# A change to a kernel

A Trainium2 kernel in raw Bass. Each change is traced through the code before it is run; then its result is given, and at the end why.

## The inputs

From the reference program:

~~~python
D_MODEL = 1024
BATCH = 1
SEQ = 256
DEPTH = 2
N_EVEN = (DEPTH + 1) // 2
N_ODD = DEPTH // 2
N_Q_HEADS = 8
N_KV_HEADS = 2
HEAD_DIM = 64
Q_GROUP = N_Q_HEADS // N_KV_HEADS
WINDOW = 128
ATTN_BLOCK = 128
ALIBI_MAX = 8.0
CONV_WIDTH_B = D_MODEL // 2
CONV_GROUPS_B = 8
CONV_K_B = 3
Q_DIM = N_Q_HEADS * HEAD_DIM
KV_DIM = N_KV_HEADS * HEAD_DIM
EVEN_IN = Q_DIM + 2 * KV_DIM + 3 * CONV_WIDTH_B
EVEN_MIX = Q_DIM + CONV_WIDTH_B
EVEN_SPLITS = (Q_DIM, Q_DIM + KV_DIM, Q_DIM + 2 * KV_DIM, Q_DIM + 2 * KV_DIM + CONV_WIDTH_B, Q_DIM + 2 * KV_DIM + 2 * CONV_WIDTH_B)
LRU_WIDTH = D_MODEL
LRU_HEADS = 8
LRU_HEAD_DIM = LRU_WIDTH // LRU_HEADS
CONV_K_C = 4
LRU_C = 8.0
D_FF = (D_MODEL * 7) // 2
N_EXPERTS = 8
TOP_K = 2
MOE_BLOCK = 128
NORM_EPS = 1e-6
NEG_INF = -1e30
MIX_WIDTH = D_MODEL
FOX_HEADS = MIX_WIDTH // (4 * HEAD_DIM)
MOBA_HEADS = MIX_WIDTH // (4 * HEAD_DIM)
RWKV_HEADS = MIX_WIDTH // (2 * HEAD_DIM)
FOX_WIDTH = FOX_HEADS * HEAD_DIM
RWKV_DECAY_LORA = 64
def setup_inputs(seed=0):
    out = dict(first_inputs(seed))
    for name, value in second_inputs(seed + 1).items():
        if name != "x":
            out[name + "_2"] = value
    return out
def setup_inputs(seed=0):
    import zlib
    import numpy as np
    out = dict(_drawn_inputs(seed))
    spreads = {}
    factors = {'hy_q_gain': 6.197,
     'hy_k_gain': 3.004,
     'rg_gate_a_b': 6.388,
     'rg_gate_x_b': 8.0,
     'ffn1_norm_2': 4.118,
     'mix_norm_2': 2.913,
     'fox_q_gain_2': 8.0,
     'fox_k_gain_2': 8.0,
     'moba_q_gain_2': 8.0,
     'moba_k_gain_2': 8.0,
     'rwkv_k_k_2': 7.026,
     'rwkv_ln_w_2': 6.002,
     'rwkv_ln_b_2': 5.882,
     'xattn_norm_2': 8.0,
     'xattn_mem_norm_2': 8.0,
     'xattn_q_gain_2': 8.0,
     'xattn_k_gain_2': 8.0,
     'ffn2_norm_2': 5.72}
    for name, (base, spread) in spreads.items():
        noise = np.random.default_rng([zlib.crc32(name.encode()), seed]).standard_normal(out[name].shape)
        drawn = base * np.exp(spread * noise) if base else spread * noise
        out[name] = __import__('jax').numpy.asarray(drawn.astype(out[name].dtype))
    for name, factor in factors.items():
        out[name] = (out[name] * factor).astype(out[name].dtype)
    return out
~~~

## The kernel

This version passes the check below. Parts that the changes do not touch are left out, as marked.

~~~python
from contextlib import ExitStack, contextmanager
import concourse.bass as bass
from concourse import mybir
F32 = mybir.dt.float32
FR = mybir.dt.float32r
I32 = mybir.dt.int32
U32 = mybir.dt.uint32
ALU = mybir.AluOpType
ACT = mybir.ActivationFunctionType
AX = mybir.AxisListType
P = 128
D = 1024
DC = D // P
S = 256
TT = S // P
HALF = 512
# ... lines 17 to 20 left out
NSLOT = 6
# ... lines 22 to 27 left out
HD = 64
RW = 64
NRW = S // RW
LEVELS = (1, 2, 4, 8, 16, 32)
# ... lines 32 to 34 left out
        self.eng, self.sem = eng, sem
# ... lines 36 to 42 left out
        for i, per in self.loops:
# ... lines 44 to 46 left out
    def next(self, name, count=1):
        self.n[name] = self.n.get(name, 0) + count
        return self.now(name)
# ... lines 50 to 65 left out
        self.at, self.used = 0, set()
    def next(self):
        s = self.at % NSLOT
        self.at += 1
        return s
def pair_of(kind, mine, j, first=False, end=False):
# ... lines 72 to 77 left out
    out, at = [], 0
# ... lines 79 to 92 left out
RW0 = FOX_IN + MOBA_IN
MIX0_LOADS = [(0, CH), (CH, CH), (2 * CH, P, 2, 2), (2 * CH + P, P)] + [(k * CH, CH) for k in range(3, 9)]
MIX1_LOADS = [(k * CH, CH) for k in (4, 5, 6, 7, 0, 1, 2, 3)]
# ... lines 96 to 101 stand in the diff
def two_deep(up):
    return lambda k: (up + k % 2, LOW + k % 2)
def mix2_at(k):
# ... lines 105 to 109 left out
N_DOUBLE = D_FF // HALF
LOWS_BEFORE = len(MIX0_LOADS) + 3 * (D_FF // CH) + len(MIX1_LOADS)
LOW_USES_BEFORE = 3 * (D_FF // CH)
SEMAPHORES = (
    "x_loaded", "out_stored",
    "hT_psum_act", "hT_psum_dve", "proj_psum", "out_psum", "scores_psum", "probsT_psum", "attn_psum",
# ... lines 116 to 132 left out
) + tuple(f"slot{s}_{what}" for s in range(NSLOT) for what in ("full", "free"))
PASS_SEMAPHORES = ("gate_up_psum", "hidden_ready", "silu_ready", "dve_done", "hi_ready", "lo_ready", "lo_used") + tuple(
    f"slot{s}_raw" for s in range(NSLOT))
ROW_DMAS, ROW_DMAS2 = 8 + 4, 25
def build(nc, A, out):
    ctx = ExitStack()
    def sb(name, shape, dt=F32):
        return ctx.enter_context(nc.sbuf_tensor(name, shape, dt))
    with ctx:
        sem = {name: ctx.enter_context(nc.semaphore(name)) for name in SEMAPHORES + PASS_SEMAPHORES}
        sem_over = sem | {name: ctx.enter_context(nc.semaphore(name + "_over")) for name in PASS_SEMAPHORES}
        banks = ctx.enter_context(nc.psum_tensor("banks", [P, 8, HALF], F32))
        gu = [banks[:, i, :] for i in range(2)]
        tr = [banks[:, 2 + i, :] for i in range(2)]
# ... lines 147 to 152 stand in the diff
        with nc.sbuf_tensor("hT_up", [P, DC, S], FR) as hT_up:
            pass
        hT = sb("hT", [P, DC, S])
        mixT = sb("mixT", [P, DC, S])
# ... lines 157 to 167 left out
        ident = sb("ident", [P, P])
# ... lines 169 to 175 left out
        lvl = sb("lvl", [P, 2, len(LEVELS), RW], mybir.dt.uint8)
# ... lines 177 to 183 left out
        epsc = sb("epsc", [P, 4])
# ... lines 185 to 201 left out
        took = sb("took", [P, 24])
# ... lines 203 to 206 left out
        with (nc.sbuf_tensor("w_up", [P, NSLOT, DC * CH], FR) as w_up,
              nc.sbuf_tensor("w_low", [P, NLOW, DC * CH], FR) as w_low,
# ... lines 209 to 211 left out
        def region(at, *shape, dt=None):
            n = 1
            for k in shape:
                n *= k
            v = arena[:, at:at + n]
            if dt is not None:
                v = v.bitcast(dt)
            if len(shape) == 2:
                return v.rearrange("p (a b) -> p a b", a=shape[0])
            if len(shape) == 3:
                return v.rearrange("p (a b c) -> p a b c", a=shape[0], b=shape[1])
            if len(shape) == 4:
                return v.rearrange("p (a b c d) -> p a b c d", a=shape[0], b=shape[1], c=shape[2])
            return v
# ... lines 226 to 235 left out
        g_r, g_i, g_t = region(6176, DC, S), region(8224, DC, S), region(10272, DC, S)
        g_m = region(12320, DC, S)
        mflat = mixT[:, :, :].rearrange("p c s -> p (c s)")
# ... lines 239 to 241 left out
        zr, fsc, sqm = region(6144, 15, S + 1), region(10000, 6, S), region(11536, 2, 2, S)
        lora_w, lw, ra = region(12560, 3, HALF), region(14336, 4, S), region(15360, 4, S)
        q2 = xn[:, :, :].rearrange("p t d -> p (t d)").rearrange("p (c s) -> p c s", s=S)
        v2 = [sg, moba_v]
        zd, kk = mixT[:, 2:6, :], region(10000, 4, S)
        inv_q, inv_k = (a.rearrange("p a b c -> p (a b c)") for a in (hot[:, :, :, :], route[:, 1:2, :, :]))
        sdec = route[:, 0, :, :].rearrange("p a b -> p (a b)").rearrange("p (c n) -> p c n", n=NRW)
        cw, ew, ei = lw, region(5120, 4, S), region(12560, 4, S)
# ... lines 250 to 255 stand in the diff
        Xb = region(17408, 4, S)
        MQ, St = region(18432, 3, 4, 2, HD), region(21504, 3, 4, HD)
        yS = region(20480, TT, HALF)
        Tm = xn[:, 0, :].rearrange("p (u s) -> p u s", s=RW)
        Um = hT[:, 0:4, :].rearrange("p c (u s) -> p (c u) s", s=RW)
        xk, xv, xq = (mem[:, 0, :].rearrange("p (h s) -> p h s", h=4), mem[:, 1, :].rearrange("p (t n) -> p t n", t=TT),
                      region(4096, 4, S))
# ... lines 263 to 284 left out
        def wrows(s):
            return ring[:, s, :].rearrange("p (k n) -> p k n", k=2)
# ... lines 287 to 315 left out
        def _(sp):
            w = Turns(sp, sem)
            slots = Slots()
            def load(parts, w=w, slots=slots, what="full"):
                s = slots.next()
                if s in slots.used:
                    sp.wait_ge(w.sem[f"slot{s}_free"], w.next(f"slot{s}_free"))
                slots.used.add(s)
                for dst, src in parts(s):
                    sp.dma_start(dst, src).then_inc(w.sem[f"slot{s}_{what}"], 16)
# ... lines 326 to 341 left out
            def load_experts(w, slots):
                Wg, Wu, Wd = (A[n][0] for n in ("moe_w_gate", "moe_w_up", "moe_w_down"))
                def tiles(parts, early):
                    for i in range(2):
# ... lines 346 to 350 left out
                        for dst, src in parts(i)(s):
                            sp.dma_start(dst, src).then_inc(w.sem[f"slot{s}_raw"], 16)
# ... lines 353 to 372 left out
                sp.wait_ge(w.sem["lo_ready"], w.next("lo_ready", NSLOT))
# ... lines 374 to 391 left out
            for s in range(NSLOT):
                w.n[f"slot{s}_free"] -= 1
# ... lines 394 to 397 left out
            def layer(l):
                load_ffn(A["ffn1_w_in_2"], A["ffn1_w_in_2"], FFN_DIM, A["ffn1_w_out_2"], l, FFN_DIM // CH)
                for c0, n, *_ in MIX2_LOADS:
# ... lines 401 to 407 stand in the diff
                for k in range(2):
                    load_rows(A["xattn_w_out_2"], l, k * CH)
# ... lines 410 to 417 left out
        def _(pe):
# ... lines 419 to 421 left out
            def take(ndma=1, w=w, slots=slots):
                s = slots.next()
                pe.wait_ge(w.sem[f"slot{s}_full"], w.next(f"slot{s}_full", 16 * ndma))
                return s
# ... lines 426 to 482 left out
            def out_proj(nslots, second_half=None):
                for k in range(nslots):
                    if second_half and k == nslots // 2:
                        pe.wait_ge(sem[second_half], w.next(second_half))
                    s = take()
                    wv = wrows(s)
                    last = k == nslots - 1
                    order = [(j, i) for j in range(2) for i in range(2 * TT)]
                    if last:
                        order.sort(key=lambda ji: ji[1])
                    for j, i in order:
                        t, h, c = i // 2, i % 2, 2 * k + j
                        ins = mm(acc[i][:, :], mixT[:, c, t * P:t * P + P], wv[:, j, h * HALF:h * HALF + HALF],
                                 start=(c == 0), stop=(c == 2 * nslots - 1))
                        if last and j == 1:
                            ins.then_inc(sem["out_psum"], 1)
                    if not last:
                        ins.then_inc(sem[f"slot{s}_free"], 1)
            def ffn(n):
                base = slots.at
                slots.at += 3 * n
                def slot(k, j):
# ... lines 505 to 519 left out
                def gate_up(k, f):
                    g, u = slot(k, 0), slot(k, 1)
                    ins = project(g, 0, f, gu[f][:, 0:S], first=(k == 0 and f == 0))
                    if f == 1:
                        ins.then_inc(sem[f"slot{g}_free"], 1)
                    project(u, 1, f, gu[f][:, S:2 * S]).then_inc(sem["gate_up_psum"], 1)
                def down(k, f, first=False, last=False):
# ... lines 527 to 531 left out
                    for i in range(2 * TT):
                        t, h = i // 2, i % 2
                        for j, (hv, wv) in enumerate([(hid_up, up), (hid_up, low), (hid_low, up)]):
                            ins = mm(acc[i][:, :], hv[:, f, t * P:t * P + P], wv[:, f, h * HALF:h * HALF + HALF],
                                     start=first and j == 0, stop=last and j == 2)
                            if f == 0 and i == 0 and j == 0:
                                ins.then_inc(sem[f"slot{u}_free"], 1)
# ... lines 539 to 558 left out
            def expert_ffn(w):
                pairs = {"gate": (DC, HALF), "up": (DC, HALF), "down": (4, D)}
                def halves(kind, *at):
                    n = pair_of(kind, *at)
                    c, width = pairs[kind]
                    return [a.rearrange("p s (c n) -> p (s c) n", c=c // 2) for a in (
                        w_up[:, 2 * (n % 3):2 * (n % 3) + 2, :], w_low[:, 2 * (n % 2):2 * (n % 2) + 2, :])]
# ... lines 566 to 758 left out
            def experts(w, again=False):
# ... lines 760 to 774 left out
                expert(1, last=True)
# ... lines 776 to 784 left out
            def layer(l):
                transpose_h(split=True)
                ffn(FFN_DIM // CH)
# ... lines 788 to 794 stand in the diff
                    two_tiles(two_deep(UP2)(k))
                end_fills()
# ... lines 797 to 799 left out
                out_proj(2)
# ... lines 801 to 803 left out
            def squares_summed(squares, bank, at):
                for a in range(squares.shape[1]):
                    for t in range(TT):
                        o = at + 4 * a + 2 * t
                        ins = mm(bank[:, o:o + 2], squares[:, a, t * P:t * P + P], blk64[:, 0:P:HD], start=True, stop=True)
# ... lines 809 to 817 left out
            def mix_projections():
# ... lines 819 to 830 left out
                def sums(i):
# ... lines 832 to 870 left out
                def lora(j):
# ... lines 872 to 876 left out
                    for p in range(4):
                        o, cs = (tr[1], acc[1])[p // 2][:, (p % 2) * S:(p % 2) * S + S], slice(p * P, p * P + P)
# ... lines 879 to 940 left out
            def rwkv():
                for n in range(4):
# ... lines 943 to 946 left out
                    for t in range(TT):
                        if n:
                            pe.wait_ge(sem["tokens_copied"], w.next("tokens_copied"))
                        for p in range(4):
                            ts = slice(t * P, t * P + P)
                            src = (zr[:, 8 + p, 1 + t * P:1 + t * P + P], Kh[:, p, ts], Bh[:, p, ts], AR[:, p, t, 0, :])[n]
                            ins = turn(tr[t][:, p * P:p * P + P], src)
                        ins.then_inc(sem["tokens_psum"], 1)
                pe.wait_ge(sem["bonus_ready"], w.next("bonus_ready"))
                for k in range(4):
# ... lines 957 to 959 left out
                    bank = (gu, acc)[k % 2]
                    for p in (2 * pp, 2 * pp + 1):
                        for cc in range(2):
                            rs, ts = slice(RW * cc, RW * cc + RW), slice(t * P + RW * cc, t * P + RW * cc + RW)
                            for i, keys in enumerate((Bh, Kh)):
                                o = (p - 2 * pp) * S + i * P
# ... lines 966 to 972 stand in the diff
                def crossed(banks_, slots_):
                    for i in range(2):
                        for j in range(slots_):
                            for k, b in enumerate(banks_):
                                yield b, k, j, (i + k) % 2
                pe.wait_ge(sem["gram_ready"], w.next("gram_ready", 2))
                for q, pair in enumerate((gu, acc[2:4])):
# ... lines 980 to 993 stand in the diff
                for k in range(n):
                    for q, pair in enumerate((gu, tr)):
                        pe.wait_ge(sem["inv_ready"], w.next("inv_ready"))
                        if k == 0 and q == 1:
# ... lines 998 to 1019 stand in the diff
                    r, u = halves(c), 8 * (c // 2) + h
                    return r, u, SW[r, u, 0, :], SW[r, u, 1, :]
                def moves(c, b, h):
                    r, u, _, wk = solved(c, h)
                    d, o = halves(h), (h // 2) * P
                    if c < NRW - 1:
                        mm(b[d, o:o + HD], wk, Bt[r, c // 2, h * HD:h * HD + HD], start=True, stop=True)
                    return mm(b[d, o + HD:o + P], wk, G[r, u, 1, :], start=True, stop=True)
                def gains(c, b, h):
                    r, u, sa, _ = solved(c, h)
                    o, cs = slice((h // 2) * HD, (h // 2) * HD + HD), slice(h * HD, h * HD + HD)
                    mm(b[halves(h), o], Bt[r, c // 2, cs], sa, start=True, stop=False)
                    return mm(b[halves(h), o], Kt[r, c // 2, cs], Vt[r, c // 2, cs], start=False, stop=True)
# ... lines 1033 to 1056 left out
                for c in range(1, NRW - 1):
                    pe.wait_ge(sem["state_ready"], w.next("state_ready"))
                    pe.wait_ge(sem["moves_copied"], w.next("moves_copied"))
                    for p in range(4):
                        for d in range(2):
                            ins = mm((gu[0], acc[2])[d][halves(d), p * HD:p * HD + HD], MQ[halves(d), c - 1, p, 0, :],
                                     St[halves(d), c - 1, p, :], start=True, stop=True)
# ... lines 1064 to 1069 left out
                for c in range(1, NRW):
                    if c == 1:
                        pe.wait_ge(sem["moves_copied"], w.next("moves_copied"))
                    elif c == 2:
# ... lines 1074 to 1088 stand in the diff
            ins.then_inc(sem["cols_psum"], 1)
            for l in range(DEPTH2):
                layer(l)
        @block.scalar
        def _(act):
# ... lines 1094 to 1103 left out
            for name, src, n in flat1:
                act.dma_start(rows[V1[name][0]:V1[name][1], 0, :],
                              src.rearrange("(r k) -> r k", k=P)).then_inc(sem["rows_loaded"], 16)
            for name, src in (("qg", A["hy_q_gain"][0]), ("kg", A["hy_k_gain"][0])):
                for h in range(2):
                    act.dma_start(rows[V1[name][0]:V1[name][1], 0, h * HD:h * HD + HD],
                                  src.rearrange("(r k) -> r k", r=1)).then_inc(sem["rows_loaded"], 16)
            def square_sum(src, wait=True):
                if wait:
                    f(root_table[:, :], epsc[:, 0:1], ACT.Sqrt)
                for t in range(TT):
# ... lines 1115 to 1119 left out
                    f(ss[:, 1, t:t + 1], ss[:, 0, t:t + 1], ACT.Sqrt, scale=1.0 / D,
                      bias=epsc[:, 0:1]).then_inc(sem["rms_ready"], 1)
# ... lines 1122 to 1129 left out
            def copy_fill(n, parts, freed=None):
                act.wait_ge(sem["proj_psum"], w.next("proj_psum"))
                for j, (dst, src, fn, kw) in enumerate(parts):
                    ins = f(dst, src, fn, **kw)
                    if j == 0 and freed is not None:
                        ins.then_inc(sem[f"slot{freed}_free"], 1)
# ... lines 1136 to 1140 left out
            def halves(n, dst, rows_, freed):
                b = gu[n % 2]
                copy_fill(n, [(dst[0:rows_, i * P:i * P + P], b[0:rows_, i * P:i * P + P], ACT.Copy, {})
                              for i in range(2)], freed)
            def proj_upper(place, loads):
                base = slots.at
                def upper(k):
                    if k < len(loads):
                        s = (base + k) % NSLOT
                        slot, half = split_views(loads[k], ring[:, s, :], w_up[:, place(k)[0], :])
                        act.wait_ge(sem[f"slot{s}_raw"], w.next(f"slot{s}_raw", 16))
                        f(half, slot, ACT.Copy).then_inc(sem["hi_ready"], 1)
                return upper
            def norm_ffn(n, gain):
                base = slots.at
                slots.at += 3 * n
                def upper(k, j):
                    s = (base + 3 * k + j) % NSLOT
                    act.wait_ge(sem[f"slot{s}_raw"], w.next(f"slot{s}_raw", 16))
                    f(w_up[:, s, :], ring[:, s, :], ACT.Copy).then_inc(sem["hi_ready"], 1)
                def silu(j):
                    act.wait_ge(sem["gate_up_psum"], w.next("gate_up_psum"))
                    f(sg[:, j, :], gu[j][:, 0:S], ACT.Silu).then_inc(sem["silu_ready"], 1)
# ... lines 1164 to 1181 left out
            def head_square(i, pair):
                f(sqb[i % 2].rearrange("p (a b) -> p a b", a=2), pair, ACT.Square).then_inc(sem["squares_ready"], 1)
            def head_root(i, inv):
# ... lines 1185 to 1187 left out
                f(rtb[i % 2], tr[i % 2][:, :], ACT.Sqrt, scale=inv, bias=epsc[:, 0:1]).then_inc(sem["root_ready"], 1)
# ... lines 1189 to 1202 left out
            def attention(units):
                n = len(units)
                for i in range(n + 2):
                    if i < n:
                        u, b = units[i], i % 2
                        act.wait_ge(sem["maxima_ready"], w.next("maxima_ready"))
                        src = sc[:, b, :, :] if ("slope" in u or "causal" in u) else sbank[b][:, :, 0:S]
# ... lines 1210 to 1222 left out
                    if i >= 2:
                        u, b = units[i - 2], acc[i % 2]
                        act.wait_ge(sem["attn_psum"], w.next("attn_psum"))
                        src = b[:, 0:2 * P].rearrange("p (h s) -> p h s", h=2) if u["wide"] else b[:, 0:P]
# ... lines 1227 to 1297 left out
            for i in range(2):
                cs = slice(4 * i, 4 * i + 4)
                f(g_r[:, cs, :], g_r[:, cs, :], ACT.Exp).then_inc(sem["decay_ready"], 1)
            for i in range(2):
                cs = slice(4 * i, 4 * i + 4)
# ... lines 1303 to 1390 left out
            def mix_projections():
# ... lines 1392 to 1411 left out
                def turned(i):
# ... lines 1413 to 1547 left out
            def rwkv():
# ... lines 1549 to 1559 left out
                for k in range(len(LEVELS) - 1):
                    for q in range(2):
                        act.wait_ge(sem["inv_x_psum"], w.next("inv_x_psum"))
                        f(Xb[:, 2 * q:2 * q + 2, :], banks[:, 2 * q:2 * q + 2, 0:S], ACT.Copy).then_inc(sem["inv_x_ready"], 1)
                for t in range(TT):
                    act.wait_ge(sem["solved_psum"], w.next("solved_psum"))
                    f(SW[:, 8 * t:8 * t + 4, :, :].rearrange("p u a d -> p (u a d)"), (gu, tr)[t][0], ACT.Copy).then_inc(sem["solved_act"], 1)
# ... lines 1567 to 1573 left out
                ins.then_inc(sem["y_copied"], 1)
                for t in range(TT):
                    act.wait_ge(sem["y_var"], w.next("y_var"))
                    f(gnst[:, 2, :], gnst[:, 1, :], ACT.Sqrt, scale=1.0 / HD, bias=epsc[:, 1:2]).then_inc(sem["y_root"], 1)
                for t in range(TT):
                    act.wait_ge(sem["yT_psum"], w.next("yT_psum"))
                    for p in range(4):
                        ins = f(mixT[:, 2 + p, t * P:t * P + P], acc[2 + t][:, p * P:p * P + P], ACT.Identity,
                                scale=col2("ln_w", p), bias=col2("ln_b", p))
# ... lines 1583 to 1587 left out
        def _(dve):
# ... lines 1589 to 1609 left out
            def norm(src, dst=xn):
                for t in range(TT):
# ... lines 1612 to 1614 left out
                    v.tensor_scalar(dst[:, t, :], src[:, t, :], ss[:, 1, t:t + 1], None, ALU.mult).then_inc(sem["xn_ready"], 1)
# ... lines 1616 to 1639 left out
            def attention_parts(units, bank_of):
                def maxima(i):
                    u, b = units[i], i % 2
                    nk = u["nk"]
                    bank = bank_of(i)
                    src = bank[:, :, 0:nk]
                    dst = sc[:, b, :, 0:nk]
                    dve.wait_ge(sem["scores_psum"], w.next("scores_psum"))
                    if "slope" in u:
# ... lines 1649 to 1653 left out
                        src = dst
                    elif "causal" in u:
                        v.tensor_tensor(dst, src, cmask[:, None, S - nk:S].to_broadcast([P, 2, nk]), ALU.add).then_inc(sem["dve_done"], w.mark("dve_done"))
                        dve.wait_ge(sem["dve_done"], w.now("dve_done"))
                        src = dst
# ... lines 1659 to 1667 left out
                def normalise(i):
# ... lines 1669 to 1676 left out
                    v.tensor_tensor(sc[:, b, :, 0:nk], sc[:, b, :, 0:nk],
                                          rsum[:, b, :, None].to_broadcast([P, 2, nk]), ALU.mult).then_inc(sem["probs_ready"], 1)
                return maxima, normalise
            def attention(units, between=()):
                n = len(units)
                maxima, normalise = attention_parts(units, lambda i: sbank[i % 2])
                for i in range(n + 1):
                    if i < n:
                        maxima(i)
                    if i:
# ... lines 1687 to 1708 stand in the diff
                def lower(k):
                    s = (base + k) % NSLOT
                    up, low = place(k)
                    slot, half, rest = split_views(loads[k], ring[:, s, :], w_up[:, up, :].bitcast(F32), w_low[:, low, :])
                    dve.wait_ge(sem["hi_ready"], w.next("hi_ready"))
                    v.tensor_tensor(rest, slot, half, ALU.subtract).then_inc(sem["lo_ready"], 1)
                return lower
            def norm_ffn(n, gain, scale, first=False):
                base = slots.at
                slots.at += 3 * n
                def lower(k, j):
                    s = (base + 3 * k + j) % NSLOT
# ... lines 1721 to 1724 left out
                def hidden_rows(j):
                    dve.wait_ge(sem["silu_ready"], w.next("silu_ready"))
                    v.tensor_tensor(sg[:, j, :], sg[:, j, :], gu[j][:, S:2 * S], ALU.mult).then_inc(sem["dve_done"], w.mark("dve_done"))
# ... lines 1728 to 1786 left out
            def setup_masks(k):
                for m, (a, b) in enumerate(((part_i[:, 0:RW], own_i), (own_i, part_i[:, 0:RW]))):
# ... lines 1789 to 1796 left out
                    v.tensor_tensor(lvl[:, m, k, :], lv_a[:, :], lv_c[:, :], ALU.mult).then_inc(sem["dve_done"], w.mark("dve_done"))
# ... lines 1798 to 1925 left out
            def expert_ffn(w):
# ... lines 1927 to 1944 left out
                def chosen(mine):
                    for i in range(2):
                        dve.wait_ge(sem["chosen_h_up"], w.next("chosen_h_up"))
                        own = slice(mine * P, mine * P + P)
                        v.tensor_tensor(hT_low[:, 4 * i:4 * i + 4, own], acc[2 + i].rearrange("p (c s) -> p c s", c=4),
                                        hT_up[:, 4 * i:4 * i + 4, own].bitcast(F32), ALU.subtract).then_inc(sem["chosen_h_ready"], 1)
# ... lines 1951 to 2018 left out
            for t in range(TT):
                v.memset(took[:, t:t + 1], 0.0).then_inc(sem["x_ready"], 1)
# ... lines 2021 to 2026 left out
            def layer(l):
                v.tensor_copy(pv[:, None, :], pv2[:, bass.ds(l, 1), :]).then_inc(sem["dve_done"], w.mark("dve_done"))
                dve.wait_ge(sem["dve_done"], w.now("dve_done"))
                norm_ffn(FFN_DIM // CH, lambda c: col2("ffn1", c), 0.5, first=(l == 0))
# ... lines 2031 to 2037 stand in the diff
                finish_h_split(lambda c: col2("xat", c))
                lower(1)
# ... lines 2040 to 2043 left out
                out_proj(2)
                norm_ffn(FFN_DIM // CH, lambda c: col2("ffn2", c), 0.5)
                slots.at += SKIP2
            def mix_projections():
# ... lines 2048 to 2055 left out
                def scaled(i):
                    dve.wait_ge(sem["spread_psum"], w.next("spread_psum"))
                    pair = q2[:, 2 * i:2 * i + 2, :]
# ... lines 2059 to 2116 left out
                for i in range(2):
                    dve.wait_ge(sem["rope_psum"], w.next("rope_psum"))
                    q, turned = q2[:, 4 + 2 * i:6 + 2 * i, :], sqm[:, i, :, :]
                    v.tensor_tensor(turned, (tr[1], acc[1])[i].rearrange("p (a b) -> p a b", a=2),
                                    sinT[:, None, :].to_broadcast([P, 2, S]), ALU.mult)
                    v.tensor_tensor(q, q, cosT[:, None, :].to_broadcast([P, 2, S]), ALU.mult).then_inc(sem["dve_done"], w.mark("dve_done"))
                    dve.wait_ge(sem["dve_done"], w.now("dve_done"))
                    v.tensor_tensor(q, q, turned, ALU.add).then_inc(sem["rope_ready"], 1)
# ... lines 2125 to 2176 left out
                v.tensor_tensor(ra[:, :, :], ra[:, :, :], kk[:, :, :], ALU.mult).then_inc(sem["dve_done"], w.mark("dve_done"))
# ... lines 2178 to 2188 left out
                ends = ew[:, :, :].rearrange("p a (c s) -> p a c s", s=RW)
                v.tensor_copy(sdec, ends[:, :, :, RW - 1])
                dve.wait_ge(sem["proj_copied"], w.next("proj_copied", 4))
# ... lines 2192 to 2201 stand in the diff
                                    ident[:, None, RW:P].to_broadcast([P, 2 * 8, RW]), ALU.add)
            def rwkv():
                for k in range(4):
                    t, pp = k // 2, k % 2
                    dve.wait_ge(sem["gram_psum"], w.next("gram_psum"))
                    for h in range(2):
                        u = 8 * t + 4 * pp + h
                        v.tensor_tensor(G[:, u:u + 3:2, :, :], (gu, acc)[k % 2][h].rearrange("p (a k s) -> p a k s", a=2, k=4),
                                        rmask[:, None, :, :].to_broadcast([P, 2, 4, RW]), ALU.mult).then_inc(sem["gram_ready"], 1)
                def put(M, q, m, k, src):
                    return v.copy_predicated(
                        M[:, 8 * q:8 * q + 8, :].rearrange("p (b j) s -> p b j s", b=2),
                        lvl[:, m, k:k + 1, None, :].to_broadcast([P, 2, 4, RW]), src)
                def quads(at, o):
                    return banks[:, at:at + 2, o:o + S].rearrange("p b (j s) -> p b j s", j=4)
                for q in range(2):
# ... lines 2218 to 2224 stand in the diff
                        v.tensor_copy(took[:, 2 * k + q:2 * k + q + 1], epsc[:, 0:1])
                        if k < len(LEVELS) - 1:
                            put(Tm, q, 0, k, quads(4 + 2 * q, S))
                        put(Um, q, 1, k, quads(4 + 2 * q, 0)).then_inc(sem["inv_ready"], 1)
                for t in range(TT):
                    dve.wait_ge(sem["solved_psum"], w.next("solved_psum"))
                    v.tensor_copy(SW[:, 8 * t + 4:8 * t + 8, :, :].rearrange("p u a d -> p (u a d)"),
                                  (gu, tr)[t][1]).then_inc(sem["solved_dve"], 1)
                def kept(c):
                    gain = (acc[2], acc[3], tr[1])[c][:, 0:S].rearrange("p (a d) -> p a d", a=4)
                    v.tensor_tensor(St[:, c, :, :], St[:, c - 1, :, :], gain, ALU.add).then_inc(sem["dve_done"], w.mark("dve_done"))
                    dve.wait_ge(sem["dve_done"], w.now("dve_done"))
                def moved(c):
                    dve.wait_ge(sem["chain_psum"], w.next("chain_psum"))
                    for d in range(2):
                        r = slice(64 * d, 64 * d + 64)
                        ins = v.tensor_tensor(St[r, c, :, :], St[r, c, :, :], (gu[0], acc[2])[d][r, 0:S].rearrange(
# ... lines 2242 to 2244 left out
                    v.tensor_tensor(St[:, c, :, :], St[:, c, :, :],
                                    sdec[:, :, c:c + 1].to_broadcast([P, 4, HD]), ALU.mult).then_inc(sem["state_ready"], w.mark("state_ready"))
# ... lines 2247 to 2251 left out
                v.tensor_tensor(St[:, 0, :, :], acc[2][:, 0:S].rearrange("p (a d) -> p a d", a=4),
                                sdec[:, :, 0:1].to_broadcast([P, 4, HD]), ALU.mult).then_inc(sem["state_ready"], w.mark("state_ready"))
# ... lines 2254 to 2265 left out
                dve.wait_ge(sem["y_copied"], w.next("y_copied"))
                for t in range(TT):
                    y = yS[:, t, :].rearrange("p (h d) -> p h d", h=8)
# ... lines 2269 to 2275 stand in the diff
                    dve.wait_ge(sem["dve_done"], w.now("dve_done"))
                    v.tensor_reduce(gnst[:, 0, :], y, AX.X, ALU.add).then_inc(sem["dve_done"], w.mark("dve_done"))
                    dve.wait_ge(sem["dve_done"], w.now("dve_done"))
                    v.tensor_scalar(gnst[:, 0, :], gnst[:, 0, :], 1.0 / HD, None, ALU.mult).then_inc(sem["dve_done"], w.mark("dve_done"))
# ... lines 2280 to 2289 left out
                for t in range(TT):
                    dve.wait_ge(sem["yT_ready"], w.next("yT_ready"))
                    o, ts = mixT[:, 2:6, t * P:t * P + P], slice(t * P, t * P + P)
                    v.tensor_tensor(o, o, bon[:, :, ts], ALU.add).then_inc(sem["dve_done"], w.mark("dve_done"))
# ... lines 2294 to 2308 left out
        def _(pool):
# ... lines 2310 to 2314 left out
            g.memset(epsc[:, 0:1], EPS).then_inc(sem["pool_done"], w.mark("pool_done"))
            pool.wait_ge(sem["pool_done"], w.now("pool_done"))
            g.memset(ident[:, :], 0.0).then_inc(sem["pool_done"], w.mark("pool_done"))
# ... lines 2318 to 2326 left out
            select(ident[:, :], [[-1, P]], ALU.not_equal, 1.0, 0, 1).then_inc(sem["pool_done"], w.mark("pool_done"))
            pool.wait_ge(sem["pool_done"], w.now("pool_done"))
            g.memset(epsc[:, 1:2], GN_EPS).then_inc(sem["first_consts_ready"], 1)
# ... lines 2330 to 2345 left out
            g.memset(keep[:, :].rearrange("p (c s) -> p c s", s=RW)[:, :, 0:1], 0.0).then_inc(sem["pool_done"], w.mark("pool_done"))
# ... lines 2347 to 2354 left out
            for k in range(4):
                for rows_, base in ((P, RW), (RW, 0)):
                    select(rmask[0:rows_, k, :], [[1, RW]], ALU.is_ge if k % 2 else ALU.is_gt, 0.0, base, -1).then_inc(sem["pool_done"], w.mark("pool_done"))
# ... lines 2358 to 2367 left out
            for h in range(2):
                g.iota(own_i[RW * h:RW * h + RW, :], [[1, RW]], base=RW * h, channel_multiplier=0).then_inc(sem["pool_done"], w.mark("pool_done"))
# ... lines 2370 to 2426 left out
~~~

## The check

Each version is built for the chip and then run in the instruction-level simulator with its race detector on. The run must end, and the outputs must be finite and agree with the reference within bounds. A version can fail by a data race, a semaphore race, a deadlock, NaN or inf, wrong values, a read of memory that it has not written, or a refusal by the build. The simulator fills memory that was never written with NaN and refuses most reads of bytes that still belong to an earlier tile.

## Change 1, to the kernel above

~~~diff
--- before.py
+++ after.py
@@ -96,6 +96,7 @@
 MIX2_LOADS = ([(3 * CH, 4, 1, P // 4), (0, CH), (CH, CH), (2 * CH, CH)]
               + [(FOX_IN + k * CH, CH) for k in range(3)]
               + [(RW0 + 6 * CH, CH), (RW0 + 7 * CH, 32)] + [(RW0 + k * CH, CH) for k in (2, 3, 0, 1, 4, 5)])
+MIX_ROWS = (0, 3, 1, 2)
 XKV_LOADS = [(k * CH, CH) for k in range(4)]
 XQ_LOADS = [(k * CH, CH) for k in range(2)]
 UP1, UP2, LOW = 4, 0, 1
@@ -147,6 +148,7 @@
         acc = [banks[:, 4 + i, :] for i in range(4)]
         sbank = [banks[:, 0:2, :], banks[:, 6:8, :]]
         hbank = acc
+        late_out = [gu[0], gu[1], acc[0], acc[1]]
         ring = sb("ring", [P, NSLOT, DC * CH])
         x = sb("x", [P, TT, D])
         xn = sb("xn", [P, TT, D])
@@ -250,6 +252,7 @@
         Bh, Kh = ra, sc[:, :, :, :].rearrange("p a b s -> p (a b) s")
         Bt, Kt, Vt = region(0, TT, HALF), region(1024, TT, HALF), pT[:, :, :, :].rearrange("p t b s -> p t (b s)")
         AR, bon = region(2048, 4, TT, 2, P), region(4096, 4, S)
+        AR4 = region(2048, 4, TT, 4, RW)
         rg = xn[:, 1, :].rearrange("p (c s) -> p c s", s=S)
         G = region(9216, 2 * 8, 4, RW)
         AA, SW = region(13312, 2 * 8, 2, HD), region(15360, 2 * 8, 2, HD)
@@ -401,7 +404,7 @@
                     load_cols(A["mix_w_in_2"], l, c0, n, what="raw")
                 for c0, n, *_ in XKV_LOADS:
                     load_cols(A["xattn_w_kv_2"], l, c0, n, what="raw")
-                for k in range(4):
+                for k in MIX_ROWS:
                     load_rows(A["mix_w_out_2"], l, k * CH)
                 for c0, n, *_ in XQ_LOADS:
                     load_cols(A["xattn_w_q_2"], l, c0, n, what="raw")
@@ -788,7 +791,6 @@
                 transpose_h(split=True)
                 mix_projections()
                 rwkv()
-                out_proj(4)
                 head_norms(2, ones)
                 transpose_h(split=True)
                 for k in range(len(XQ_LOADS)):
@@ -966,7 +968,7 @@
                                 for h in range(2):
                                     r = slice(64 * h, 64 * h + 64)
                                     ins = mm(bank[h][rs, o:o + P], keys[r, p, ts],
-                                             AR[r, p, t, :, RW * cc:RW * cc + RW], start=True, stop=True)
+                                             AR4[r, p, t, (slice(1, 3), slice(0, 4, 3))[cc], :], start=True, stop=True)
                     ins.then_inc(sem["gram_psum"], 1)
                 def halves(c):
                     return slice(RW * (c % 2), RW * (c % 2) + RW)
@@ -980,14 +982,16 @@
                     if q == 1:
                         pe.wait_ge(sem["gram_ready"], w.next("gram_ready", 2))
                     for b, k, j, c in crossed(pair, 4):
-                        r = halves(c)
-                        ins = mm(b[r, j * RW:j * RW + RW], G[r, 8 * q + 4 * k + j, 0, :], ident[r, r],
+                        r, ro = halves(c), halves(c + 1)
+                        mm(b[r, j * RW:j * RW + RW], G[r, 8 * q + 4 * k + j, 0, :], ident[r, r],
+                           start=True, stop=True)
+                        ins = mm(b[ro, S + j * RW:S + j * RW + RW], ident[r, r], G[r, 8 * q + 4 * k + j, 0, :],
                                  start=True, stop=True)
                     ins.then_inc(sem["inv_y_psum"], 1)
                 pe.wait_ge(sem["tokens_copied"], w.next("tokens_copied", 2))
                 for b, t, h, c in crossed(tr, 8):
                     r = halves(c)
-                    ins = mm(b[r, h * HD:h * HD + HD], G[r, 8 * t + h, 2, :], Vt[r, t, h * HD:h * HD + HD],
+                    ins = mm(b[halves(c + 1), h * HD:h * HD + HD], G[r, 8 * t + h, 2, :], Vt[r, t, h * HD:h * HD + HD],
                              start=True, stop=True)
                 ins.then_inc(sem["akv_psum"], 1)
                 n = len(LEVELS) - 1
@@ -998,22 +1002,22 @@
                             pe.wait_ge(sem["akv_ready"], w.next("akv_ready"))
                         for b, i, j, c in crossed(pair, 4):
                             r, u = halves(c), 8 * q + 4 * i + j
-                            ins = mm(b[r, j * RW:j * RW + RW], G[r, u, 0, :], Tm[r, u, :], start=True, stop=True)
+                            ins = mm(b[halves(c + 1), j * RW:j * RW + RW], G[r, u, 0, :], Tm[r, u, :], start=True, stop=True)
                         ins.then_inc(sem["inv_x_psum"], 1)
                     for q in range(2):
                         pe.wait_ge(sem["inv_x_ready"], w.next("inv_x_ready"))
                         for b, i, j, c in crossed(acc[2 * q:2 * q + 2], 4):
-                            r, u = halves(c), 8 * q + 4 * i + j
-                            x_ = Xb[r, 2 * q + i, j * RW:j * RW + RW]
-                            ins = mm(b[r, j * RW:j * RW + RW], x_, Um[r, u, :], start=True, stop=True)
+                            r, ro, u = halves(c), halves(c + 1), 8 * q + 4 * i + j
+                            x_ = Xb[ro, 2 * q + i, j * RW:j * RW + RW]
+                            ins = mm(b[ro, j * RW:j * RW + RW], x_, Um[ro, u, :], start=True, stop=True)
                             if k < n - 1:
-                                ins = mm(b[r, S + j * RW:S + j * RW + RW], Um[r, u, :], x_, start=True, stop=True)
+                                ins = mm(b[r, S + j * RW:S + j * RW + RW], Um[ro, u, :], x_, start=True, stop=True)
                         ins.then_inc(sem["inv_y_psum"], 1)
                 for t in range(TT):
                     pe.wait_ge(sem["inv_ready"], w.next("inv_ready"))
                     for b, i, j, c in crossed((gu, tr)[t], 4):
-                        r, u = halves(c), 8 * t + 4 * i + j
-                        ins = mm(b[r, j * P:j * P + P], Um[r, u, :], AA[r, u, :, :].rearrange("p a d -> p (a d)"),
+                        r, ro, u = halves(c), halves(c + 1), 8 * t + 4 * i + j
+                        ins = mm(b[r, j * P:j * P + P], Um[ro, u, :], AA[ro, u, :, :].rearrange("p a d -> p (a d)"),
                                  start=True, stop=True)
                     ins.then_inc(sem["solved_psum"], 1)
                 def solved(c, h):
@@ -1074,15 +1078,40 @@
                         pe.wait_ge(sem["state_ready"], w.next("state_ready"))
                     for p in range(4):
                         for d in range(2):
-                            ins = mm((tr[0], gu[1])[d][halves(c), (c // 2) * S + p * HD:(c // 2) * S + p * HD + HD],
+                            ins = mm((tr[0], acc[3])[d][halves(c), (c // 2) * S + p * HD:(c // 2) * S + p * HD + HD],
                                      MQ[halves(d), c - 1, p, 1, :], St[halves(d), c - 1, p, :], start=True, stop=True)
                 ins.then_inc(sem["carry_y_psum"], 1)
-                for t in range(TT):
+                def out_tile(s, j, c, first=False):
+                    for i in range(2 * TT):
+                        t, h = i // 2, i % 2
+                        ins = mm(late_out[i][:, :], mixT[:, c, t * P:t * P + P], wrows(s)[:, j, h * HALF:h * HALF + HALF],
+                                 start=first, stop=False)
+                    return ins
+                def turn_y(t):
                     pe.wait_ge(sem["y_normed"], w.next("y_normed"))
                     for p in range(4):
                         ins = turn(acc[2 + t][:, p * P:p * P + P], yS[:, t, p * P:p * P + P])
                     ins.then_inc(sem["yT_psum"], 1)
+                pe.wait_ge(sem["y_copied"], w.next("y_copied"))
+                s = take()
+                out_tile(s, 0, 0, first=True)
+                out_tile(s, 1, 1).then_inc(sem[f"slot{s}_free"], 1)
+                turn_y(0)
+                s = take()
+                out_tile(s, 0, 6)
+                turn_y(1)
+                out_tile(s, 1, 7).then_inc(sem[f"slot{s}_free"], 1)
                 pe.wait_ge(sem["rwkv_ready"], w.next("rwkv_ready"))
+                s = take()
+                out_tile(s, 0, 2)
+                out_tile(s, 1, 3).then_inc(sem[f"slot{s}_free"], 1)
+                s = take()
+                for i in range(2 * TT):
+                    t, h = i // 2, i % 2
+                    for j in range(2):
+                        ins = mm(late_out[i][:, :], mixT[:, 4 + j, t * P:t * P + P],
+                                 wrows(s)[:, j, h * HALF:h * HALF + HALF], start=False, stop=(j == 1))
+                    ins.then_inc(sem["out_psum"], 1)
             pe.wait_ge(sem["rows2_loaded"], w.next("rows2_loaded", 16 * ROW_DMAS2 * DEPTH2))
             for l in range(DEPTH2):
                 ins = turn(tr[0][:, l * N2:l * N2 + N2], rows[0:N2, 1 + l, :])
@@ -1687,22 +1716,22 @@
                         normalise(i - 1)
                     if i < len(between):
                         between[i]()
-            def add_x(scale, freed, summed):
+            def add_x(scale, freed, summed, sums=acc):
                 for i in range(2 * TT):
                     dve.wait_ge(sem[summed], w.next(summed))
                     o = x[:, i // 2, (i % 2) * HALF:(i % 2) * HALF + HALF]
                     if scale == 1.0:
-                        ins = v.tensor_tensor(o, o, acc[i][:, :], ALU.add)
+                        ins = v.tensor_tensor(o, o, sums[i][:, :], ALU.add)
                     else:
-                        ins = v.scalar_tensor_tensor(o, acc[i][:, :], scale, o, ALU.mult, ALU.add)
+                        ins = v.scalar_tensor_tensor(o, sums[i][:, :], scale, o, ALU.mult, ALU.add)
                     if i % 2:
                         ins.then_inc(sem["x_ready"], 1)
                     elif i == 2 * TT - 2:
                         dve.wait_ge(sem[summed], w.now(summed) + 1)
                         v.memset(took[:, 0:1], 0.0).then_inc(sem[f"slot{freed}_free"], 1)
-            def out_proj(nslots):
+            def out_proj(nslots, sums=acc):
                 slots.at += nslots
-                add_x(1.0, (slots.at - 1) % NSLOT, "out_psum")
+                add_x(1.0, (slots.at - 1) % NSLOT, "out_psum", sums)
             def proj_lower(place, loads):
                 base = slots.at
                 slots.at += len(loads)
@@ -2031,7 +2060,7 @@
                 norm(x)
                 mix_projections()
                 rwkv()
-                out_proj(4)
+                out_proj(4, late_out)
                 norm(x)
                 lower = proj_lower(two_deep(UP2), XQ_LOADS)
                 lower(0)
@@ -2192,10 +2221,11 @@
                 for t in range(TT):
                     ts = slice(t * P, t * P + P)
                     v.tensor_tensor(AR[:, :, t, 1, :], r_[:, :, ts], ew[:, :, ts], ALU.mult)
-                    before = AR[:, :, t, 0, :].rearrange("p a (c s) -> p a c s", s=RW)
-                    keys = kk[:, :, ts].rearrange("p a (c s) -> p a c s", s=RW)
-                    v.tensor_tensor(before[:, :, :, 1:RW], keys[:, :, :, 1:RW], ends[:, :, 2 * t:2 * t + 2, 0:RW - 1], ALU.mult)
-                    ins = v.tensor_copy(before[:, :, :, 0], keys[:, :, :, 0])
+                keys = kk[:, :, :].rearrange("p a (c s) -> p a c s", s=RW)
+                for cc in range(2):
+                    before = AR4[:, :, :, 1 - cc, :]
+                    v.tensor_tensor(before[:, :, :, 1:RW], keys[:, :, cc:NRW:2, 1:RW], ends[:, :, cc:NRW:2, 0:RW - 1], ALU.mult)
+                    ins = v.tensor_copy(before[:, :, :, 0], keys[:, :, cc:NRW:2, 0])
                 ins.then_inc(sem["gram_in"], 1)
                 for M in (Tm, Um):
                     v.tensor_tensor(M, ident[:, None, 0:RW].to_broadcast([P, 2 * 8, RW]),
@@ -2218,7 +2248,7 @@
                     dve.wait_ge(sem["inv_y_psum"], w.next("inv_y_psum"))
                     v.tensor_copy(took[:, q:q + 1], epsc[:, 0:1])
                     put(Tm, q, 0, 0, quads(0 if q == 0 else 6, 0))
-                    put(Um, q, 1, 0, G[:, 8 * q:8 * q + 8, 0, :].rearrange("p (b j) s -> p b j s", b=2)).then_inc(sem["inv_ready"], 1)
+                    put(Um, q, 1, 0, quads(0 if q == 0 else 6, S)).then_inc(sem["inv_ready"], 1)
                 for k in range(1, len(LEVELS)):
                     for q in range(2):
                         dve.wait_ge(sem["inv_y_psum"], w.next("inv_y_psum"))
@@ -2269,7 +2299,7 @@
                     def head(i):
                         return gnst[:, i, :, None].to_broadcast([P, 8, HD])
                     r = slice(0 if t else RW, P)
-                    for d, b in enumerate((tr[0], gu[1])):
+                    for d, b in enumerate((tr[0], acc[3])):
                         ins = v.tensor_tensor(y[r, d:8:2, :], y[r, d:8:2, :],
                                               b[r, t * S:t * S + S].rearrange("p (a d) -> p a d", a=4), ALU.add)
                     ins.then_inc(sem["dve_done"], w.mark("dve_done"))
~~~

### Trace

1. Hunks in order.
   - `MIX_ROWS = (0, 3, 1, 2)`: new row-load order.
   - `late_out`: banks 0, 1, 4, 5.
   - `AR4`: second view of arena columns 2048 onward.
   - SP: `for k in MIX_ROWS`.
   - PE `layer`: `out_proj(4)` removed.
   - Gram: right operand taken from `AR4`.
   - Level 0: a second matmul into columns S onward, `akv` output into the other half.
   - Inverse loop and solve: `X`, `Um`, `AA` use `halves(c + 1)`.
   - `carry_y`: `gu[1]` becomes `acc[3]`. Output projection interleaved after it.
   - DVE: `add_x`/`out_proj` take `sums`; call is `out_proj(4, late_out)`.
   - DVE: `before` written through `AR4`.
   - DVE: level-0 `Um` source is PSUM. Carry read from `acc[3]`.

2. Do the loads match their consumers? SP loads rows k*256, chunks 2k and 2k+1: (0,1), (6,7), (2,3), (4,5). PE takes four slots with chunks 0,1, then 6,7, then 2,3, then `4 + j`. They match.

3. `AR4` sizes: `region(2048, 4, TT, 4, RW)` is 4·2·4·64 = 2048 words, as is `AR` (4·2·2·128). Blocks 0,1 are `AR[...,0,:]`; blocks 2,3 are `AR[...,1,:]`, r of chunk 0 and chunk 1. `before = AR4[:, :, :, 1 - cc, :]` puts chunk 0 in block 1 and chunk 1 in block 0. Gram for cc=0 takes `slice(1, 3)`: before0, r0. For cc=1 `slice(0, 4, 3)` gives blocks 0 and 3: before1, r1. Both are 64×2×64 as before. `keys[:, :, cc:NRW:2, 1:RW]` names chunks 0,2 or 1,3, which is chunk 2t+cc; shapes are [P,4,2,63] on all three operands, the old rank. All blocks are written before `gram_in`, whose increment sits on the last copy.

4. Who else reads `AR[..., 0, :]`? The token turn, n=3, transposes `AR[:, p, t, 0, :]`: block 0 (chunk 1) lands on partitions 0-63, chunk 0 on 64-127. The `AA` half is therefore swapped. `akv` now goes to `b[halves(c + 1), ...]`, also swapped. The copies into `AA` are left out; their destination was full `AA` under the old layout, and nothing printed makes them depend on the half. The solve reads `AA[ro]` with `Um[ro]` and writes `b[r]`, so `SW[r]`, read by `solved`, keeps its place.

5. Inverse, c=0 (r = 0:64, ro = 64:128). Level 0: `ident[r, r]` with `G[r]` gives G at `b[ro, S + ...]`; the transpose of G goes to `b[r, ...]`. DVE puts columns 0:S into `Tm`, S:2S into `Um`. Both matrices start as identity in both halves. The `Um` source `quads(0 if q == 0 else 6, S)` indexes bank k, slot j, i.e. u = 8q+4k+j, and both c fill all 128 partitions, so no unwritten bytes are read.
   Iteration: G[r] and Tm[r] give X at ro; ACT copies columns 0:S of the banks, both halves, to `Xb`; `x_ = Xb[ro]`. `mm(b[ro, j*RW...], x_, Um[ro])` is the `Um` update at ro, read by `quads(4 + 2*q, 0)`. `mm(b[r, S + ...], Um[ro], x_)` is the `Tm` update at r, read by `quads(.., S)`. Each pair of operands shares partitions. For k = 4, the last, only the `Um` part is made, and DVE skips `Tm` at level 5.

6. Do the level masks differ between halves? `own_i` has base `RW * h` in half h and is compared with the partition number, so both carry the same 64 offset. The remaining mask arithmetic is left out. The names give a block comparison on levels 1 to 32, which an offset of 64 leaves unchanged.

7. Bank reuse around level 0. Before q=0 PE waits two more `gram_ready`, before q=1 two more again, so the DVE reads of banks 0, 1, 4, 5 have ended in time. Banks 0, 1 are next written by X after `inv_ready`, whose increment is now on the `put` that reads columns S onward. Banks 6, 7 are rewritten for q=1 only after `inv_ready` and `inv_x_ready`. Ordered.

8. Row tiles. Does the swap put two row tiles in one bank × quadrant at once? In `crossed` at j=3, i=0: bank 0 gets row tile 0 into both column halves, then bank 1 gets row tile 1 into both, then at i=1 bank 0 gets row tile 1. The PSUM page of the Trainium skill warns that overlapping writes from different row tiles collide. Call these m1,m2 (bank 0), m3,m4 (bank 1), m5,m6 (bank 0). m5 uses the same array tile as m3, so it follows m3's stream; the TensorE page has MATMULs starting in program order, so m3 starts no earlier than m2, and all streams are 64 columns. m5 begins when m2's equal stream has ended. m6 follows m4, which leaves m1 behind likewise. The inverse loop has the same pattern. No overlap is shown.

9. `carry_y` into `acc[3]`. `kept(1)` reads `acc[3][:, 0:S]`. Could carry c=1 overwrite it? The chain loop runs c = 1, 2, each with a `state_ready` wait; the second demands state 1, incremented after `kept(1)` and `moved(1)`. The carry loop follows. `kept(2)` and `moved(2)` read banks 3, 0 and 6, not 7. Whether another left-out result sits in `acc[3]` columns 256:512 is not printed. DVE reads `tr[0]` and `acc[3]` in the same d order. `turn_y(1)` overwrites bank 7 only after the second `y_normed`, later than both carry reads on DVE.

10. `late_out` start. Banks 0, 1, 4, 5 are written after `y_copied`. Bank 0 was last read in `moved(2)`, and carry c=2 waits `state_ready`. Bank 1 was the old carry target at an earlier point, so its contents were already free there. Banks 4, 5 depend on ACT's y copies, lines left out, whose last carries `y_copied`. ACT increments it once per layer, PE and DVE each wait once in printed lines. ACT reaches it before any wait on `y_var`, so there is no cycle.

11. Is `mixT` 0, 1, 6, 7 written by then? The lines of ACT's `mix_projections` that consume `attn_psum` are left out. `Kh` lies on `sc` and `Vt` on `pT`, attention's buffers, so attention ends before `rwkv`. `y_copied` comes later on ACT's queue, which the PSUM page gives as strict FIFO, with engine-attached updates firing at completion.

12. Accumulation: `first=True` starts each of four banks once at chunk 0; every later tile has start=False. Between them only `turn_y` runs, in banks 6, 7, so no bits of banks 0, 1, 4, 5 are cleared. The last slot gives `out_psum` four increments, one per i, with stop at j=1. The first three slots are freed by PE after their second tile; the fourth by DVE in `add_x`, with `(slots.at - 1) % NSLOT`. The counts equal those of the removed call.

13. After the projection: `head_norms(2, ones)` may run while DVE reads banks 0 and 1. `head_root` reads `tr[i % 2]`, which places those sums in banks 2, 3; its body is left out. `transpose_h` needs `xn_ready`, incremented by `norm(x)`, which follows the whole `add_x` on DVE. Chunks 2 to 5 are still read after `rwkv_ready`.

14. Forecast: no printed line yields a fault. The riskiest accesses are the carry into `acc[3]`, closed by the chain loop's second `pe.wait_ge(sem["state_ready"], ...)`, and the half swap, closed by the solve's `Um[ro, u, :], AA[ro, u, :, :]`. What remains is the left-out bank use near `y_copied` and in `head_norms`. A pass is expected.

Verdict before the run: it passes the check (chance of passing: 83 in 100).

### Result

The version failed with a data race.

~~~text
PsumBankConflict: PSUM bank conflict (core 0): PE WRITE(banks) and the earlier PE WRITE(banks) both use PSUM bank 0, partitions 64-95, and nothing orders them: the earlier instruction is PE instruction #9728 and engine PE is only synchronized with PE instructions through #9698. PSUM collision: two Tensor Engine matmuls from different row tiles (stationary operands at SBUF partitions 0 and 64, tiling mode 64x64) write the same PSUM bank quadrant (partitions 64-127 and 64-127) without ordering. The PE array runs different row tiles of one tiling mode concurrently; on trn2 this is NRT error 1004 (PSUM_COLLISION) at 4 or more fp32 columns per matmul and silently wrong sums at 1-2 columns.
Prior Instruction I-12930 :  PE Matmult out=[dt.float32@banks_set+262592:[[4096, 64], [1, 64]]] in=[dt.float32@arena_set+9984:[[22528, 64], [1, 64]], dt.float32@ident_set:[[128, 64], [1, 64]]] start_tensor_calc=True stop_tensor_calc=True tile_size=(64, 64) tile_position=(0, 64) 
Current Instruction I-12933 :  PE Matmult out=[dt.float32@banks_set+262144:[[4096, 64], [1, 64]]] in=[dt.float32@ident_set+8256:[[128, 64], [1, 64]], dt.float32@arena_set+1451008:[[22528, 64], [1, 64]]] start_tensor_calc=True stop_tensor_calc=True tile_size=(64, 64) tile_position=(64, 64) 
~~~

## Trying a fix

Both writes belong to level 0 of q=0. The prior one, tile (0, 64), puts `G[r, 3, 0, :]` at bank 0 column 448 (S + 192) on partitions 64-127, for j=3, c=0. The current one, tile (64, 64), transposes `G[r, 0, 0, :]` into column 0 of the same partitions, for j=0, c=1. A wait or an explicit drain orders row tiles of one tiling mode, and neither lies between: PE is synchronized through #9698, the prior is #9728. Step 8 relied on stream timing instead. The added matmul into `b[ro, S + ...]` set this off; the inverse loop's `b[ro, ...]` and `b[r, S + ...]` repeat it. Without a wait or an explicit drain between the writes, each bank quadrant here needs one row tile. Giving each result kind its own bank, eight slots of 64 columns, supplies this without waits and keeps the swapped halves; `quads` must read accordingly.

~~~diff
--- before.py
+++ after.py
@@ -983,8 +983,8 @@
                         pe.wait_ge(sem["gram_ready"], w.next("gram_ready", 2))
                     for b, k, j, c in crossed(pair, 4):
-                        r, ro = halves(c), halves(c + 1)
-                        mm(b[r, j * RW:j * RW + RW], G[r, 8 * q + 4 * k + j, 0, :], ident[r, r],
+                        r, ro, o = halves(c), halves(c + 1), (4 * k + j) * RW
+                        mm(pair[0][r, o:o + RW], G[r, 8 * q + 4 * k + j, 0, :], ident[r, r],
                            start=True, stop=True)
-                        ins = mm(b[ro, S + j * RW:S + j * RW + RW], ident[r, r], G[r, 8 * q + 4 * k + j, 0, :],
+                        ins = mm(pair[1][ro, o:o + RW], ident[r, r], G[r, 8 * q + 4 * k + j, 0, :],
                                  start=True, stop=True)
                     ins.then_inc(sem["inv_y_psum"], 1)
@@ -1010,7 +1010,8 @@
                             r, ro, u = halves(c), halves(c + 1), 8 * q + 4 * i + j
                             x_ = Xb[ro, 2 * q + i, j * RW:j * RW + RW]
-                            ins = mm(b[ro, j * RW:j * RW + RW], x_, Um[ro, u, :], start=True, stop=True)
+                            o = (4 * i + j) * RW
+                            ins = mm(acc[2 * q][ro, o:o + RW], x_, Um[ro, u, :], start=True, stop=True)
                             if k < n - 1:
-                                ins = mm(b[r, S + j * RW:S + j * RW + RW], Um[ro, u, :], x_, start=True, stop=True)
+                                ins = mm(acc[2 * q + 1][r, o:o + RW], Um[ro, u, :], x_, start=True, stop=True)
                         ins.then_inc(sem["inv_y_psum"], 1)
                 for t in range(TT):
@@ -2243,11 +2244,11 @@
                         M[:, 8 * q:8 * q + 8, :].rearrange("p (b j) s -> p b j s", b=2),
                         lvl[:, m, k:k + 1, None, :].to_broadcast([P, 2, 4, RW]), src)
-                def quads(at, o):
-                    return banks[:, at:at + 2, o:o + S].rearrange("p b (j s) -> p b j s", j=4)
+                def quads(at):
+                    return banks[:, at, :].rearrange("p (b j s) -> p b j s", b=2, j=4)
                 for q in range(2):
                     dve.wait_ge(sem["inv_y_psum"], w.next("inv_y_psum"))
                     v.tensor_copy(took[:, q:q + 1], epsc[:, 0:1])
-                    put(Tm, q, 0, 0, quads(0 if q == 0 else 6, 0))
-                    put(Um, q, 1, 0, quads(0 if q == 0 else 6, S)).then_inc(sem["inv_ready"], 1)
+                    put(Tm, q, 0, 0, quads(0 if q == 0 else 6))
+                    put(Um, q, 1, 0, quads(1 if q == 0 else 7)).then_inc(sem["inv_ready"], 1)
                 for k in range(1, len(LEVELS)):
                     for q in range(2):
@@ -2255,6 +2256,6 @@
                         v.tensor_copy(took[:, 2 * k + q:2 * k + q + 1], epsc[:, 0:1])
                         if k < len(LEVELS) - 1:
-                            put(Tm, q, 0, k, quads(4 + 2 * q, S))
-                        put(Um, q, 1, k, quads(4 + 2 * q, 0)).then_inc(sem["inv_ready"], 1)
+                            put(Tm, q, 0, k, quads(5 + 2 * q))
+                        put(Um, q, 1, k, quads(4 + 2 * q)).then_inc(sem["inv_ready"], 1)
                 for t in range(TT):
                     dve.wait_ge(sem["solved_psum"], w.next("solved_psum"))
~~~

In the Tm bank of level 0 each row tile writes its own half, in the Um bank the other half; the inverse loop likewise. No quadrant then sees two row tiles within a group. Eight slots of 64 fill 512 columns exactly, and semaphore counts stay. The new risk is a mismatched slot order between PE and `quads`; both use 4k + j. A second fault around the early output projection or `head_norms`, in left-out lines, may have been hidden. Chance of passing: 82 in 100.

The patched version passed the check.

The run confirms the pairing of banks and slots in PE and `quads`; nothing ran on a chip. The patch cures the fault with no wait added and no part of the change given up. The inverse-loop hunks were never tested alone, so their need is not proven. The forecast's "the inverse loop likewise" is reversed: there the `Um` bank `acc[2 * q]` takes each row tile's own half, and the `Tm` bank the other half.

## Why change 1 failed

The deciding rule is in the message and on the PSUM page of the Trainium skill: different row tiles of one tiling mode must not write one bank quadrant without ordering, and that ordering is left to software. Before the change both loops wrote only `b[r, ...]` from row tile `r`, so each quadrant had one row tile.

Chip: the page measured error 1004 when such writes overlap. Whether these two overlap, with two matmuls between them, is not settled.

The trace in hindsight. Step 8 went wrong. It named the exact pair, m2 and m5, and the right page warning, then closed with "m5 begins when m2's equal stream has ended" and "No overlap is shown". That treated program-order starts and equal 64-column streams as an ordering. The TensorE page gives concurrent tiles starts about 4 ns apart. The step also leaned on m3 holding m5 back, and on m4 holding m6 behind m1. Both are inferences about pipelining, not waits. Step 14 repeated the error with "no printed line yields a fault".

The printed code showed the change. Listing (row tile, output half) per bank would have shown both pairings.

"The inverse loop has the same pattern" was true and marked a second site, likely the same fault. No run reached it with the faulty layout. The patched version separates the banks there too.

To carry over. When a change alters the operand partitions, the output partitions or the bank of a matmul, list the row tile and output quadrant of every matmul into that bank. Two row tiles of one tiling mode that write one bank quadrant need a real wait or an explicit drain between them, or outputs in separate banks or quadrants; issue order with equal stream lengths is not enough for the check.
